# A change to a kernel

A Trainium2 kernel in raw Bass. Each change is traced through the code before it is run; then its result is given, and at the end why.

## The inputs

From the reference program:

~~~python
D_MODEL = 1024
BATCH = 1
SEQ = 256
DEPTH = 2
N_HEADS = 8
HEAD_DIM = D_MODEL // N_HEADS
ROT_DIM = HEAD_DIM // 4
ROPE_THETA = 500000.0
D_FF = ((8 * D_MODEL // 3 + 255) // 256) * 256
MOBA_BLOCK = 256
MOBA_TOPK = 3
MOBA_Q_CHUNK = 64
SB_Q_BLOCK = 128
N_A_LAYERS = DEPTH // 2
N_B_LAYERS = DEPTH - N_A_LAYERS
DEEPNORM_ALPHA = (2.0 * DEPTH) ** 0.25
DEEPNORM_BETA = (8.0 * DEPTH) ** -0.25
LN_EPS = 1e-5
N_SUB = 3
NEG_INF = -1e30
kernel_name = 'yoco_moba_stickbreak_macaron_deepnorm_adaln'
_drawn_inputs = setup_inputs
def setup_inputs(seed: int = 0) -> dict:
    key = jax.random.key(seed)
    ks = jax.random.split(key, 14)
    d, f = D_MODEL, D_FF
    nrm = jax.random.normal
    return {
        'x': nrm(ks[0], (BATCH, SEQ, d), jnp.float32),
        'c': nrm(ks[1], (BATCH, d), jnp.float32),
        'w_ada': nrm(ks[2], (DEPTH, d, 3 * N_SUB * d), jnp.float32) * (0.1 * d ** -0.5),
        'b_ada': nrm(ks[3], (DEPTH, 3 * N_SUB * d), jnp.float32) * 0.01,
        'ln_g': 1.0 + 0.02 * nrm(ks[4], (DEPTH, N_SUB, d), jnp.float32),
        'ln_b': 0.02 * nrm(ks[5], (DEPTH, N_SUB, d), jnp.float32),
        'w_ffn_in': nrm(ks[6], (DEPTH, 2, d, 2 * f), jnp.float32) * d ** -0.5,
        'w_ffn_out': nrm(ks[7], (DEPTH, 2, f, d), jnp.float32) * (f ** -0.5 * DEEPNORM_BETA),
        'w_qkv_a': nrm(ks[8], (N_A_LAYERS, d, 3 * d), jnp.float32) * d ** -0.5,
        'w_q_b': nrm(ks[9], (N_B_LAYERS, d, d), jnp.float32) * d ** -0.5,
        'w_kv_ada': nrm(ks[10], (d, 2 * d), jnp.float32) * (0.1 * d ** -0.5),
        'b_kv_ada': nrm(ks[11], (2 * d,), jnp.float32) * 0.01,
        'w_kv_b': nrm(ks[12], (d, 2 * d), jnp.float32) * d ** -0.5,
        'w_o': nrm(ks[13], (DEPTH, d, d), jnp.float32) * (d ** -0.5 * DEEPNORM_BETA),
    }
def setup_inputs(seed=0):
    import zlib
    import numpy as np
    out = dict(_drawn_inputs(seed))
    spreads = {}
    factors = {'b_ada': 8.0, 'b_kv_ada': 8.0}
    for name, (base, spread) in spreads.items():
        noise = np.random.default_rng([zlib.crc32(name.encode()), seed]).standard_normal(out[name].shape)
        drawn = base * np.exp(spread * noise) if base else spread * noise
        out[name] = __import__('jax').numpy.asarray(drawn.astype(out[name].dtype))
    for name, factor in factors.items():
        out[name] = (out[name] * factor).astype(out[name].dtype)
    return out
~~~

## The kernel

This version passes the check below. Parts that the changes do not touch are left out, as marked.

~~~python
from contextlib import ExitStack
import numpy as np
import concourse.bass as bass
from concourse import mybir
F32 = mybir.dt.float32
F32R = mybir.dt.float32r
BF16 = mybir.dt.bfloat16
ACT = mybir.ActivationFunctionType
ALU = mybir.AluOpType
AX = mybir.AxisListType
P = 128
D = 1024
SEQ = 256
KT = D // P
TT = SEQ // P
HEADS = 8
# ... lines 17 to 19 left out
STEPS = DFF // 256
# ... lines 21 to 24 left out
CH = 2048
RAW = 5
STAGED = 8
SPL = 5
MODS = 9
# ... lines 30 to 33 left out
N_QKV = N_FFN[0] + FFN_CHUNKS
N_WO = [N_QKV + 12, 0]
N_FFN[1] = N_WO[0] + 4
N_KV = N_FFN[1] + FFN_CHUNKS
N_FFN[2] = N_KV + 8
N_Q = N_FFN[2] + FFN_CHUNKS
N_WO[1] = N_Q + 4
N_FFN[3] = N_WO[1] + 4
N_ALL = N_FFN[3] + FFN_CHUNKS
KV = 2
ORDER = [(0, 0), (0, 1), (0, 3), (0, 4), (0, 6), (0, 7), (0, 2), (0, 5),
# ... lines 45 to 47 left out
BIAS_AT = [{0: 0, KV: MODS, 1: MODS + 2}[layer] + j for layer, j in ORDER]
def unit(layer, j):
    return ORDER.index((layer, j))
H_OF = [(unit(0, 0), unit(0, 1), None),
# ... lines 52 to 54 left out
        (unit(1, 0), unit(1, 1), None),
        (unit(1, 3), unit(1, 4), 3),
        (unit(1, 6), unit(1, 7), 4)]
GATE_OF = [unit(0, 2), unit(0, 5), unit(0, 8), unit(1, 2), unit(1, 5), unit(1, 8)]
# ... lines 59 to 66 stand in the diff
C_ALL = 768
NORM_OF_FFN = [0, 2, 3, 5]
LAST_CHUNK = [N_FFN[0] + FFN_CHUNKS - 1, N_WO[0] + 3, N_FFN[1] + FFN_CHUNKS - 1,
              N_FFN[2] + FFN_CHUNKS - 1, N_WO[1] + 3, N_FFN[3] + FFN_CHUNKS - 1]
# ... lines 71 to 108 left out
    loads, last, found = [0] * 4, [0] * 4, {}
    for u in range(2, UNITS):
        for row in range(8):
# ... lines 112 to 116 left out
ROW_AT = row_places()
FREED_BY = {unit(KV, 0): 1, unit(1, 3): 2, unit(1, 8): 4}
def build(nc, x, c, w_ada, b_ada, ln_g, ln_b, w_ffn_in, w_ffn_out, w_qkv_a, w_q_b,
          w_kv_ada, b_kv_ada, w_kv_b, w_o, consts, out):
    ctx = ExitStack()
    with ctx:
        def sb(name, shape, dt=F32):
            return ctx.enter_context(nc.sbuf_tensor(name, shape, dt))
        def sem(name):
            return ctx.enter_context(nc.semaphore(name))
        raw = sb("raw", [P, RAW, CH])
        w_hi = sb("w_hi", [P, SPL, CH], F32R)
        w_lo = sb("w_lo", [P, SPL, CH], F32R)
        ada = sb("ada", [P, 2, 1024])
        acc = sb("acc", [P, 1024])
        x_sb = sb("x_sb", [P, TT, D])
        hT_hi = sb("hT_hi", [P, KT, SEQ], F32R)
        hT_lo = sb("hT_lo", [P, KT, SEQ], F32R)
# ... lines 135 to 137 left out
        tmp = sb("tmp", [P, 1536])
        h_full = sb("h_full", [P, KT, P])
        gate = sb("gate", [P, D])
        g_row = sb("g_row", [P, D])
        b_row = sb("b_row", [P, D])
        qT = sb("qT", [P, HEADS, SEQ])
        kT = sb("kT", [P, HEADS, SEQ])
        v_sb = sb("v_sb", [P, TT, D])
        cst = sb("cst", [P, C_ALL])
        modT = sb("modT", [P, UNITS, KT])
        coef = sb("coef", [P, len(H_OF), 2, KT])
        rowsT = sb("rowsT", [P, 256])
        cond = sb("cond", [P, 8])
        total = sb("total", [P, 2 * TT])
        nmean = sb("nmean", [P, TT])
        sq = sb("sq", [P, TT])
        sd = sb("sd", [P, TT])
        rstd = sb("rstd", [P, TT])
# ... lines 156 to 160 left out
        eps_t = sb("eps_t", [P, 1])
        mx = sb("mx", [P, HEADS, 2])
        nmx = sb("nmx", [P, HEADS, 2])
        rs = sb("rs", [P, HEADS, 2])
# ... lines 165 to 171 stand in the diff
        strict = cst[:, C_STRICT:C_STRICT + P]
        keep = cst[:, C_KEEP:C_KEEP + P]
        ident_b, causal_b, strict_b = (masks[:, i, :] for i in range(3))
        cos_t = [cst[:, C_COS + ROT * t:C_COS + ROT * (t + 1)] for t in range(TT)]
        sin_t = [cst[:, C_SIN + ROT * t:C_SIN + ROT * (t + 1)] for t in range(TT)]
        silu_t = [tmp[:, 1024:1280], tmp[:, 0:256]]
        a_full = [tmp[:, 1280:1536], tmp[:, 256:512]]
        prob = tmp[:, 0:768].rearrange("p (j t) -> p j t", j=2)
        stick = tmp[:, :].rearrange("p (j t) -> p j t", j=4)
        sp_t = gate[:, 0:768].rearrange("p (j t) -> p j t", j=2)
        q_tok = [h_full[:, 4 * t:4 * t + 4, :].rearrange("p k n -> p (k n)") for t in range(TT)]
        rope_cos = [tmp[:, 1024 + 256 * t:1152 + 256 * t].rearrange("p (g r) -> p g r", g=4) for t in range(TT)]
        rope_sin = [tmp[:, 1152 + 256 * t:1280 + 256 * t].rearrange("p (g r) -> p g r", g=4) for t in range(TT)]
        z = qT[:, :, :].rearrange("p (t h) s -> p t (h s)", t=TT)
        ada_rows = [ada[:, 0, :], ada[:, 1, :], z[:, 0, :], z[:, 1, :]]
        h_fulls = [h_full[:, :, :], tmp[:, 0:1024].rearrange("p (k t) -> p k t", k=KT)]
        psum = ctx.enter_context(nc.psum_tensor("psum", [P, 8, 512], F32))
        gu = [psum[:, 0, :], psum[:, 1, :]]
        misc = [psum[:, 2, :], psum[:, 3, :]]
        misc2 = psum[:, 2:4, :].rearrange("p b n -> p (b n)")
        y = [psum[:, 4 + i, :] for i in range(4)]
        y_tok = [psum[:, 4 + 2 * t:6 + 2 * t, :].rearrange("p b n -> p (b n)") for t in range(TT)]
        raw_in = [sem(f"raw_in{i}") for i in range(RAW)]
        w_hi_ready = sem("w_hi_ready")
# ... lines 196 to 203 stand in the diff
        acc_steps = sem("acc_steps")
        sums_hi_ready = sem("sums_hi_ready")
        sums_lo_ready = sem("sums_lo_ready")
        unit_out = sem("unit_out")
# ... lines 208 to 210 left out
        x_in = [sem(f"x_in{t}") for t in range(TT)]
# ... lines 212 to 216 left out
        rows_ready = sem("rows_ready")
# ... lines 218 to 223 left out
        coef_ready = sem("coef_ready")
# ... lines 225 to 233 left out
        head_kept = sem("head_kept")
# ... lines 235 to 253 left out
        yT_lo_ready = sem("yT_lo_ready")
# ... lines 255 to 264 left out
        def ada_view(w):
            return w.rearrange("(p k) n -> p k n", k=8)
        def inner_chunk(slot, w, start, half):
            to = slot.rearrange("p (k g n) -> p k g n", k=4, g=2)
            rows = rows_by_tile(w)[:, 4 * half:4 * half + 4, :]
            return [(to[:, :, g, :], rows[:, :, start + g * DFF:start + g * DFF + 256]) for g in range(2)]
        def columns_chunk(slot, w, start, half):
            to = slot.rearrange("p (k n) -> p k n", k=4)
            rows = rows_by_tile(w)[:, 4 * half:4 * half + 4, start:start + 512]
            return [(to[:, 2 * i:2 * i + 2, :], rows[:, 2 * i:2 * i + 2, :]) for i in range(2)]
        def rows_chunk(slot, w, start):
# ... lines 276 to 283 stand in the diff
            return w_hi[:, SPLIT[n][0], :]
        def lo_of(n):
            return w_lo[:, SPLIT[n][0], :]
        @block.sync
        def _(sp):
# ... lines 289 to 296 stand in the diff
                w_in, w_out = w_ffn_in[f // 2, f % 2], w_ffn_out[f // 2, f % 2]
                for s in range(STEPS):
                    n = IN_PAIR[f][s]
                    for half in range(2):
# ... lines 301 to 305 left out
                    if f == 0 and s == 2:
                        sp.dma_start(cst[:, P:], consts[:, P:]).then_inc(cst_in, 16)
# ... lines 308 to 312 left out
                        load(n + half, columns_chunk(slot_of(n + half), w, start, half))
            def load_wo(layer):
                for j in range(4):
                    n = N_WO[layer] + j
# ... lines 317 to 349 stand in the diff
            load_wo(0)
            load_ffn(1)
            load_pairs(KV_PAIRS, w_kv_b, (D, 0, 512, D + 512))
            load_ffn(2)
# ... lines 354 to 356 left out
            for t in range(TT):
                for half in range(2):
                    sp.wait_ge(x_ready, 2 * 5 + 2 * t + half + 1)
                    cols = slice(half * (D // 2), (half + 1) * (D // 2))
                    sp.dma_start(out[0, t * P:(t + 1) * P, cols], x_sb[:, t, cols]).then_inc(out_done, 16)
            sp.wait_ge(out_done, 64)
        @block.gpsimd
        def _(pool):
            def load_unit(u):
                layer, j = ORDER[u]
                w, b = (w_kv_ada, b_kv_ada) if layer == KV else (w_ada[layer], b_ada[layer])
                if u in GATE_OF:
# ... lines 369 to 371 left out
                    nc.gpsimd.memset(gate[:, :], 0.0).then_inc(gate_cleared, 1)
                    pool.wait_ge(gate_cleared, g + 1)
                    pool.dma_start(gate[0:1, :], b[j * D:(j + 1) * D].rearrange("(a n) -> a n", a=1))\
                        .then_inc(bias_in, 16)
# ... lines 376 to 383 stand in the diff
                        .then_inc(ada_in[place], 16)
            for u in range(STAGED // 4, UNITS):
                load_unit(u)
        sums_hi, sums_lo = (h[:, 0:4, :].rearrange("p k t -> p (k t)") for h in (hT_hi, hT_lo))
# ... lines 388 to 391 left out
        def step_bank(f, s, t):
            return misc[t] if (f, s) == (0, 1) else gu[t]
        def unit_turned(f, s):
            return FIRST_UNIT[f] is not None and s % 2 == 0 and 1 < s < STEPS - 1
        def inner_bank(f, s, t):
            bank = gu[t] if s == STEPS - 1 or (f, s) == (0, 0) or (t == 0 and unit_turned(f, s)) else misc[t]
# ... lines 398 to 406 left out
        def turn_place(i, t, k):
# ... lines 408 to 410 left out
            else:
                bank, at = ((misc + y[0:2]) if t == 0 else (y[2:4] + misc))[pair], (k % 2) * P
            return bank[:, at:at + P]
        def value_bank(layer, h):
            return (misc if layer == 0 and h < 4 else gu)[h % 2][:, 0:SEQ]
# ... lines 416 to 427 left out
        def _(act):
            def split_hi(n):
                act.wait_ge(raw_in[n % RAW], 32 * (n // RAW + 1))
                if SPLIT[n][1] is not None:
                    act.wait_ge(w_used, used(SPLIT[n][1]))
                nc.scalar.activation(hi_of(n), slot_of(n), ACT.Copy).then_inc(w_hi_ready, 1)
# ... lines 434 to 488 left out
            def keep_unit(u, tiles=KT):
                act.wait_ge(unit_out, u - 1)
                for k in range(tiles):
                    src = misc[k // 4][:, (k % 4) * P:(k % 4 + 1) * P]
# ... lines 493 to 495 left out
            def gate_hi(i, last_use):
                act.wait_ge(w_used, used(last_use))
                act.wait_ge(acc_steps, MORE_STEPS + 8 * GATE_OF[i] + 8)
                nc.scalar.activation(sums_hi, acc[:, :], ACT.Copy).then_inc(sums_hi_ready, 1)
# ... lines 500 to 508 left out
            def h_pair(i, t, half):
                act.wait_ge(turned, turned_count(i, t, half))
                act.wait_ge(coef_ready, coef_count(i, half))
# ... lines 512 to 544 left out
            def keep_yT(layer, h):
                act.wait_ge(pv_ready, HEADS * layer + h + 1)
                nc.scalar.activation(yT_part(h, 0), value_bank(layer, h), ACT.Copy).then_inc(yT_hi_ready, 1)
            def keep_values(n, t, group):
                wait_tile(act, n, t)
                nc.scalar.activation(v_sb[:, t, 512 * group:512 * group + 512], gu[t], ACT.Copy).then_inc(tile_kept, 1)
# ... lines 551 to 553 left out
            def keep_heads(n, t, side, group, scale=1.0):
                act.wait_ge(tile_turned, tile_count(TURNED, n, t))
                nc.scalar.activation(side[:, 4 * group:4 * group + 4, t * P:(t + 1) * P],
                                     misc[t].rearrange("p (g t) -> p g t", g=4), ACT.Copy, scale=scale)\
                  .then_inc(head_kept, 1)
# ... lines 559 to 561 left out
            for r, w in enumerate((ln_g, ln_b)):
                act.dma_start(tmp[0:48, r * P:(r + 1) * P], w.rearrange("l s (k p) -> (l s k) p", p=P))\
                   .then_inc(rows_in, 16)
            for block_, row, b, first, rows in ((0, 0, b_ada[0], 0, 72), (0, 72, b_kv_ada, 0, 8),
                                                (1, 0, b_kv_ada, 8, 8), (1, 8, b_ada[1], 0, 72)):
                act.dma_start(tmp[row:row + rows, (2 + block_) * P:(3 + block_) * P],
                              b.rearrange("(k p) -> k p", p=P)[first:first + rows, :]).then_inc(rows_in, 16)
            act.wait_ge(c_in, 16)
            nc.scalar.activation(cond[:, :], cond[:, :], ACT.Silu).then_inc(cond_ready, 1)
            act.wait_ge(rows_turned, 1)
            nc.scalar.activation(rowsT[:, :], misc[1][:, 0:256], ACT.Copy).then_inc(rows_ready, 1)
            split_hi(0)
            for half in range(2):
                for t in range(TT):
# ... lines 576 to 582 stand in the diff
            n = N_QKV
            q0, k0, q1, k1, v0, v1 = QKV_PAIRS
            def soft_exp(h):
                act.wait_ge(nmax_ready, h + 1)
# ... lines 587 to 592 left out
            def keep_probT(h):
                act.wait_ge(probT_ready, h + 1)
                nc.scalar.activation(qT[:, h, :], y[2 + h % 2][:, 0:SEQ], ACT.Copy)
                nc.scalar.activation(kT[:, h, 0:P], y[2 + h % 2][:, SEQ:384], ACT.Copy).then_inc(probT_kept, 1)
# ... lines 597 to 600 left out
            keep_heads(q0, 0, qT, 0)
            split_hi(n + 4)
            keep_tile(k0, 0)
            keep_heads(q0, 1, qT, 0)
            split_hi(n + 5)
            keep_tile(k0, 1)
            keep_heads(k0, 0, kT, 0)
# ... lines 608 to 610 left out
            keep_heads(k0, 1, kT, 0)
# ... lines 612 to 614 left out
            keep_heads(q1, 0, qT, 1)
# ... lines 616 to 694 left out
            def stick_logs(h):
                act.wait_ge(z_ready, h + 1)
                if h >= 4:
                    act.wait_ge(pv_ready, HEADS + h - 3)
# ... lines 699 to 718 left out
            keep_heads(q1, 0, qT, 1, SCALE)
            split_hi(N_WO[1] + 2)
            keep_tile(q1, 1)
            for h in range(2, HEADS + 3):
                if h < HEADS:
                    stick_logs(h)
                if h <= HEADS + 1:
                    stick_weights(h - 2)
                if h == 2:
                    keep_heads(q1, 1, qT, 1, SCALE)
# ... lines 729 to 734 left out
                if h > HEADS:
                    split_hi(N_WO[1] + h - 6)
            split_hi(N_WO[1] + 5)
# ... lines 738 to 744 left out
        def _(dve):
            steps = [0]
            def own(instruction):
                steps[0] += 1
                instruction.then_inc(dve_step, 1)
                dve.wait_ge(dve_step, steps[0])
            def split_lo(n):
# ... lines 752 to 768 stand in the diff
                if q == 0 and 0 in rows:
                    if u == 2:
                        dve.wait_ge(start_sums, 2)
                    else:
                        dve.wait_ge(unit_out, u - 2)
                for r in rows:
                    place, loads, _ = ROW_AT[u, 2 * q + r]
                    part = ada_rows[place]
                    dve.wait_ge(ada_in[place], 16 * loads)
                    factor = cond[:, 2 * q + r:2 * q + r + 1]
                    if q == 0 and r == 0:
                        if u not in GATE_OF:
                            nc.vector.tensor_scalar(acc[:, :], part, factor, None, ALU.mult)\
                              .then_inc(acc_steps, 1)
                            continue
                        dve.wait_ge(bias_in, 16 * GATE_OF.index(u) + 16)
                        base = gate[:, :]
                    else:
                        dve.wait_ge(acc_steps, MORE_STEPS + 8 * u + 2 * q + r)
                        base = acc[:, :]
                    nc.vector.scalar_tensor_tensor(out=acc[:, :], in0=part, scalar=factor, in1=base,
# ... lines 790 to 799 stand in the diff
            def coefficients(i):
                shift, scale, norm_i = H_OF[i]
                dve.wait_ge(mod_ready, kept(scale))
                a, b = coef[:, i, 0, :], coef[:, i, 1, :]
                both = modT[:, shift:scale + 1, :]
                own(nc.vector.tensor_tensor(both, both, biasT[:, BIAS_AT[shift]:BIAS_AT[scale] + 1, :], ALU.add))
                if norm_i is None:
                    nc.vector.tensor_copy(b, modT[:, shift, :])
                    nc.vector.tensor_scalar_add(a, modT[:, scale, :], 1.0).then_inc(coef_ready, 1)
                    return
                g_t = lnT[:, 0, norm_i * KT:(norm_i + 1) * KT]
                b_t = lnT[:, 1, norm_i * KT:(norm_i + 1) * KT]
                own(nc.vector.scalar_tensor_tensor(out=b, in0=modT[:, scale, :], scalar=1.0, in1=b_t,
                                                   op0=ALU.add, op1=ALU.mult))
                own(nc.vector.tensor_tensor(b, b, modT[:, shift, :], ALU.add))
                nc.vector.scalar_tensor_tensor(out=a, in0=modT[:, scale, :], scalar=1.0, in1=g_t,
                                               op0=ALU.add, op1=ALU.mult).then_inc(coef_ready, 1)
            def inner(f, s, t):
# ... lines 818 to 820 left out
                nc.vector.tensor_tensor(a_full[t], step_bank(f, s, t)[:, 256:512], silu_t[t], ALU.mult).then_inc(a_ready, 1)
# ... lines 822 to 825 left out
            def ffn(f, operands, norm_before=None):
                n, i, first_unit = N_FFN[f], NORM_OF_FFN[f], FIRST_UNIT[f]
                def quarter(s, t):
                    at = 2 * s + t - 1
                    if at >= 16:
                        for row in ((0, 1, 2), (3, 4, 5), (6, 7), ())[at - 16]:
                            accumulate(GATE_OF[i], row // 2, (row % 2,))
# ... lines 833 to 886 left out
            def h_pair(i, t, half):
                dve.wait_ge(turned, turned_count(i, t, half))
                dve.wait_ge(coef_ready, coef_count(i, half))
# ... lines 890 to 906 left out
            def residual(i, t, half):
# ... lines 908 to 911 left out
                cols = slice(half * (D // 2), (half + 1) * (D // 2))
# ... lines 913 to 916 left out
            def mean(t):
                nc.vector.tensor_scalar(nmean[:, t:t + 1], total[:, 2 * t:2 * t + 1], total[:, 2 * t + 1:2 * t + 2],
                                        -1.0 / D, ALU.add, ALU.mult).then_inc(mean_ready, 1)
            def normalise(i, t):
                dve.wait_ge(sd_ready, 2 * i + t + 1)
                own(nc.vector.reciprocal(rstd[:, t:t + 1], sd[:, t:t + 1]))
                for half in range(2):
                    part = z[:, t, half * (D // 2):(half + 1) * (D // 2)]
                    nc.vector.tensor_scalar(part, part, nmean[:, t:t + 1], rstd[:, t:t + 1],
                                            ALU.add, ALU.mult).then_inc(xn_ready, 1)
            def x_scaled(i, t):
                dve.wait_ge(ln_row_in, 32 * (i + 1))
                dve.wait_ge(xn_ready, 4 * i + 2 * t + 2)
                nc.vector.tensor_tensor(x_sb[:, t, :], z[:, t, :], g_row[:, :], ALU.mult).then_inc(x_scaled_done, 1)
            def x_shifted(i, t):
                dve.wait_ge(x_scaled_done, 2 * i + t + 1)
                nc.vector.tensor_tensor(x_sb[:, t, :], x_sb[:, t, :], b_row[:, :], ALU.add).then_inc(x_ready, 1)
# ... lines 934 to 946 left out
            def last_norm(i):
                def centred(t):
                    nc.vector.scalar_tensor_tensor(out=x_sb[:, t, :], in0=z[:, t, :], scalar=nmean[:, t:t + 1],
                                                   in1=g_row[:, :], op0=ALU.add, op1=ALU.mult).then_inc(centre_done, 1)
                def scaled(t):
                    dve.wait_ge(sd_ready, 2 * i + t + 1)
                    own(nc.vector.reciprocal(rstd[:, t:t + 1], sd[:, t:t + 1]))
                    dve.wait_ge(centre_done, t + 1)
                    for half in range(2):
                        cols = slice(half * (D // 2), (half + 1) * (D // 2))
                        nc.vector.scalar_tensor_tensor(out=x_sb[:, t, cols], in0=x_sb[:, t, cols],
                                                       scalar=rstd[:, t:t + 1], in1=b_row[:, cols],
                                                       op0=ALU.mult, op1=ALU.add).then_inc(x_ready, 1)
# ... lines 960 to 973 left out
            def keep_yT(layer, h):
                dve.wait_ge(yT_hi_ready, HEADS * layer + h + 1)
                nc.vector.tensor_tensor(yT_part(h, 1), value_bank(layer, h), yT_part(h, 0).bitcast(F32),
                                        ALU.subtract).then_inc(yT_lo_ready, 1)
            nc.vector.memset(eps_t[:, :], EPS)
            nc.vector.memset(neg_ones[:, :], -1.0)
            nc.vector.memset(one[:, :], 1.0)
# ... lines 981 to 1003 stand in the diff
            n = N_QKV
            q0, k0, q1, k1, v0, v1 = QKV_PAIRS
            def rope(pair, t):
# ... lines 1007 to 1014 left out
                nc.vector.tensor_tensor(rope_cos[t], x_rot, cos_t[t].unsqueeze(1).to_broadcast(wide), ALU.mult)
                own(nc.vector.tensor_tensor(rope_sin[t], x_rot, sin_t[t].unsqueeze(1).to_broadcast(wide), ALU.mult))
                nc.vector.tensor_tensor(to[:, :, 0:half], rope_cos[t][:, :, 0:half], rope_sin[t][:, :, half:ROT], ALU.subtract)
                nc.vector.tensor_tensor(to[:, :, half:ROT], rope_cos[t][:, :, half:ROT], rope_sin[t][:, :, 0:half], ALU.add)\
                  .then_inc(rope_done, 1)
            def soft_max(h):
                dve.wait_ge(score_ready, h + 1)
                nc.vector.reduce_max(mx[:, h, 0:1], y[h % 2][:, 0:P], AX.X)
                own(nc.vector.reduce_max(mx[:, h, 1:2], y[h % 2][:, P:384], AX.X))
                nc.vector.tensor_scalar(nmx[:, h, :], mx[:, h, :], -SCALE, None, ALU.mult).then_inc(nmax_ready, 1)
            def soft_scale(h):
                dve.wait_ge(exp_done, h + 1)
                own(nc.vector.reciprocal(rinv[:, h, :], rs[:, h, :]))
                nc.vector.tensor_scalar(prob[:, h % 2, 0:P], prob[:, h % 2, 0:P], rinv[:, h, 0:1], None, ALU.mult)
                nc.vector.tensor_scalar(prob[:, h % 2, P:384], prob[:, h % 2, P:384], rinv[:, h, 1:2], None,
                                        ALU.mult).then_inc(prob_ready, 1)
            gate_unit = GATE_OF[1]
# ... lines 1032 to 1106 left out
            coefficients(4)
# ... lines 1108 to 1118 left out
            n, gate_unit = N_Q, GATE_OF[4]
            split_lo(n + 2)
            accumulate(gate_unit, 0)
# ... lines 1122 to 1124 left out
            split_lo(N_WO[1])
            def stick_sums(h):
# ... lines 1127 to 1129 left out
                own(nc.vector.scalar_tensor_tensor(out=sp_t[:, h % 2, :], in0=y[h % 4][:, 0:384], scalar=0.0,
                                                   in1=stick[:, h % 4, :], op0=ALU.max, op1=ALU.add))
                nc.vector.tensor_tensor(sp_t[:, h % 2, 0:P], sp_t[:, h % 2, 0:P], keep, ALU.mult)
                nc.vector.tensor_tensor(sp_t[:, h % 2, SEQ:384], sp_t[:, h % 2, SEQ:384], keep, ALU.mult)\
                  .then_inc(keepsum_ready, 1)
            for h in range(HEADS + 3):
                if h < HEADS:
                    stick_sums(h)
                if h < 2:
# ... lines 1139 to 1155 stand in the diff
            last_norm(5)
        @block.tensor
        def _(pe):
            def three(dst, stat, mov, start, stop):
                (s_hi, s_lo), (m_hi, m_lo) = stat, mov
                nc.tensor.matmul(dst, s_hi, m_hi, start=start, stop=False)
                nc.tensor.matmul(dst, s_hi, m_lo, start=False, stop=False)
                return nc.tensor.matmul(dst, s_lo, m_hi, start=False, stop=stop)
# ... lines 1164 to 1177 left out
            def turn_x(i, t):
                for k in range(KT):
                    last = nc.tensor.transpose(turn_place(i, t, k), x_sb[:, t, k * P:(k + 1) * P], ident)
                last.then_inc(turned, 2)
            def turn_unit(u):
                pe.wait_ge(acc_steps, MORE_STEPS + 8 * u + 8)
                for k in range(KT):
                    last = nc.tensor.transpose(misc[k // 4][:, (k % 4) * P:(k % 4 + 1) * P],
                                               acc[:, k * P:(k + 1) * P], ident)
                last.then_inc(unit_out, 1)
            def spread_gate(i):
                pe.wait_ge(sums_lo_ready, i + 1)
                for half in range(2):
                    cols = slice(half * 512, (half + 1) * 512)
                    nc.tensor.matmul(misc[half], neg_ones_r[:, :], sums_hi[:, cols], start=True, stop=False)
                    last = nc.tensor.matmul(misc[half], neg_ones_r[:, :], sums_lo[:, cols], start=False, stop=True)
                last.then_inc(unit_out, 1)
            def stay_busy(times):
                for _ in range(times):
                    nc.tensor.matmul(gu[0][:, 0:256], zeros[:, 0:P], zeros[:, :], start=True, stop=True)
            def wide(n, t, h=None, between=(None, None)):
                at_k, other = between
                for k in range(KT):
# ... lines 1201 to 1207 left out
                    last = three(gu[t], h_tok(k, t), w_half(n, k), k == 0, k == KT - 1)
# ... lines 1209 to 1212 left out
            def half_tile(s, t, half):
                n = IN_PAIR[0][s]
                pe.wait_ge(w_lo_ready, half_of(n, half) + 1)
                for k in range(4 * half, 4 * half + 4):
                    if k % 2 == 0:
                        pe.wait_ge(h_lo_ready, split_count(0, t, k // 2))
                    last = three(step_bank(0, s, t), h_tok(k, t), w_half(n, k), k == 0, k == KT - 1)
                if t == 1:
# ... lines 1221 to 1239 stand in the diff
                    for j in range(2):
                        hi, lo = operand(j, t)
                        m, dst = w_rows(n, j, half), y[2 * t + half]
                        nc.tensor.matmul(dst, hi, m[0], start=first and j == 0, stop=False)
                        nc.tensor.matmul(dst, hi, m[1], start=False, stop=False)
                        end = nc.tensor.matmul(dst, lo, m[0], start=False, stop=last and j == 1)
                return end
            def last_rows(chunks, operands, ready, i, between=None):
                for half in range(2):
                    for c in (1, 2):
# ... lines 1250 to 1253 left out
                        if half == 0 and c == 1 and between is not None:
                            between()
# ... lines 1256 to 1264 left out
            def lead(n, i):
                wide(n, 0, H_AFTER_NORM[i], between=(6, lambda: turn_normed(i, 1)))
# ... lines 1267 to 1275 left out
            def ffn(f, norm_before=None):
                first_unit, h, pairs = FIRST_UNIT[f], H_OF_FFN[f], IN_PAIR[f]
                if f == 0:
# ... lines 1279 to 1290 left out
                    add_rows(o, inner(0), 1, first=True).then_inc(w_used, 1)
# ... lines 1292 to 1300 left out
                for s in range(2 if f == 0 else 1, STEPS):
# ... lines 1302 to 1325 left out
                    add_rows(o, inner(s - 1), 1, first=s == 1).then_inc(w_used, 1)
# ... lines 1327 to 1330 left out
                last_rows([out_chunk(f, s) for s in steps], [inner(s) for s in steps],
                          lambda c, t: inner_done(f, STEPS - 3 + c, t), i,
                          between=lambda: turn_inner(f, STEPS - 1, 1))
            def turn_tile(n, t):
# ... lines 1335 to 1339 left out
                if count > 2:
                    pe.wait_ge(head_kept, count - 2)
                for g in range(4):
                    last = nc.tensor.transpose(misc[t][:, g * P:(g + 1) * P], q_tok[t][:, g * P:(g + 1) * P], ident)
                last.then_inc(tile_turned, 1)
            def project(n, t, between=(None, None)):
                pe.wait_ge(tile_kept, 2 * PROJECTIONS.index(n) - 2 + t + 1)
                wide(n, t, between=between)
            def weigh_values(layer, h, first, second):
                if layer == 0:
                    pe.wait_ge(probT_kept, h + 1)
                if h >= 2:
                    pe.wait_ge(yT_lo_ready, HEADS * layer + h - 1)
                dst = value_bank(layer, h)
                nc.tensor.matmul(dst, v_sb[:, 0, h * DH:(h + 1) * DH], first, start=True, stop=False)
                nc.tensor.matmul(dst[:, P:SEQ], v_sb[:, 1, h * DH:(h + 1) * DH], second, start=False, stop=True)\
# ... lines 1356 to 1358 left out
            def output_rows(layer, j, tiles=(0, 1)):
                pe.wait_ge(yT_lo_ready, HEADS * layer + 2 * j + 2)
                pe.wait_ge(w_lo_ready, N_WO[layer] + j + 1)
                for t in tiles:
# ... lines 1363 to 1371 stand in the diff
            for r in range(2):
                last = nc.tensor.transpose(misc[1][:, 48 * r:48 * r + 48], tmp[0:48, r * P:(r + 1) * P],
                                           ident[0:48, 0:48])
            for block_ in range(2):
                last = nc.tensor.transpose(misc[1][:, 96 + 80 * block_:176 + 80 * block_],
# ... lines 1377 to 1404 stand in the diff
                if h >= 2:
                    pe.wait_ge(exp_done, h - 1)
                s = y[h % 2]
                nc.tensor.matmul(s[:, 0:P], qT[:, h, 0:P], kT[:, h, 0:P], start=True, stop=False)
                nc.tensor.matmul(s[:, 0:P], ident_b, causal_b, start=False, stop=True)
                nc.tensor.matmul(s[:, P:384], qT[:, h, P:SEQ], kT[:, h, :], start=True, stop=False)
# ... lines 1411 to 1454 left out
            pe.wait_ge(head_kept, 8)
# ... lines 1456 to 1491 left out
            pe.wait_ge(head_kept, 12)
# ... lines 1493 to 1496 left out
            project(q1, 0, between=(3, lambda: (turn_tile(q0, 0), turn_tile(q0, 1))))
            def stick_scores(h):
                pe.wait_ge(head_kept, 12 + 2 * (h // 4) + 2)
                s = y[h % 4]
                nc.tensor.matmul(s[:, 0:SEQ], kT[:, h, 0:P], qT[:, h, :], start=True, stop=True)
                nc.tensor.matmul(s[:, SEQ:384], kT[:, h, P:SEQ], qT[:, h, P:SEQ], start=False, stop=True,
                                 skip_group_check=True).then_inc(z_ready, 1)
            def stick_log_weights(h):
                pe.wait_ge(keepsum_ready, h + 1)
                s, first, second = y[h % 4], sp_t[:, h % 2, 0:SEQ], sp_t[:, h % 2, SEQ:384]
                for dst, stat, mov in ((s[:, 0:SEQ], tri, first), (s[:, P:SEQ], neg_ones[:, :], second),
                                       (s[:, SEQ:384], tri, second), (s[:, 0:P], ident_b, strict_b),
                                       (s[:, SEQ:384], ident_b, strict_b)):
                    last = nc.tensor.matmul(dst, stat, mov, start=False, stop=True, skip_group_check=True)
                last.then_inc(stick_ready, 1)
            for h in range(HEADS + 3):
                if h < HEADS:
                    stick_scores(h)
                if h == 1:
                    project(q1, 1, between=(4, lambda: turn_tile(q1, 0)))
                if h == 2:
                    turn_tile(q1, 1)
                if 2 <= h <= HEADS + 1:
                    stick_log_weights(h - 2)
                if h == 3:
                    pe.wait_ge(tile_kept, tile_count(PROJECTIONS, q1, 1))
                if h >= 3:
# ... lines 1524 to 1532 stand in the diff
def shape_constants():
    row, col = np.arange(P)[:, None], np.arange(P)[None, :]
    a = np.zeros((P, C_ALL), np.float32)
    a[:, C_ID:C_ID + P] = row == col
    a[:, C_TRI:C_TRI + P] = np.where(row >= col, -1.0, 0.0)
    a[:, C_CAUSAL:C_CAUSAL + P] = np.where(col > row, -1e30, 0.0)
    a[:, C_STRICT:C_STRICT + P] = np.where(row >= col, -1e30, 0.0)
    a[:, C_KEEP:C_KEEP + P] = row < col
    half = ROT // 2
    freq = np.power(np.float32(500000.0), -np.arange(half, dtype=np.float32) * np.float32(2.0) / np.float32(ROT))
    angle = np.arange(SEQ, dtype=np.float32)[:, None] * freq.astype(np.float32)[None, :]
    for t in range(TT):
# ... lines 1545 to 1548 left out
def kernel(**inputs):
# ... lines 1550 to 1560 left out
    args.append(nc.dram_tensor("out", (1, SEQ, D), F32, kind="ExternalOutput").ap())
# ... lines 1562 to 1564 left out
~~~

## The check

Each version is built for the chip and then run in the instruction-level simulator with its race detector on. The run must end, and the outputs must be finite and agree with the reference within bounds. A version can fail by a data race, a semaphore race, a deadlock, NaN or inf, wrong values, a read of memory that it has not written, or a refusal by the build. The simulator fills memory that was never written with NaN and refuses most reads of bytes that still belong to an earlier tile.

## Change 1, to the kernel above

~~~diff
--- before.py
+++ after.py
@@ -59,8 +59,8 @@
 def kept(u):
     return sum(v not in GATE_OF for v in range(2, u + 1))
 FIRST_UNIT = [unit(0, 3), unit(KV, 0), unit(1, 3), None]
-START_PRODUCTS = (32, 28, 16)
-MORE_STEPS = 8
+START_PRODUCTS = (24, 36, 16)
+MORE_STEPS = 1
 GATE_W = [0.5, 1.0, 0.5, 0.5, 1.0, 0.5]
 C_ID, C_TRI, C_CAUSAL, C_STRICT, C_KEEP, C_COS, C_SIN = (
     0, 128, 256, 384, 512, 640, 704)
@@ -165,7 +165,7 @@
         rinv = sb("rinv", [P, HEADS, 2])
         lnT = rowsT[:, 0:96].rearrange("p (r n) -> p r n", r=2)
         biasT = rowsT[:, 96:256].rearrange("p (u k) -> p u k", k=KT)
-        acc0 = tmp[:, 1024:1536]
+        acc0 = tmp[:, 512:1536]
         ident = cst[:, C_ID:C_ID + P]
         tri = cst[:, C_TRI:C_TRI + P]
         causal = cst[:, C_CAUSAL:C_CAUSAL + P]
@@ -196,8 +196,7 @@
         w_lo_ready = sem("w_lo_ready")
         w_used = sem("w_used")
         ada_in = [sem(f"ada_in{i}") for i in range(4)]
-        staged_in = [sem(f"staged_in{i}") for i in range(STAGED + 2)]
-        staged_used = sem("staged_used")
+        staged_in = [sem(f"staged_in{i}") for i in range(STAGED + 1)]
         start_sums = sem("start_sums")
         bias_in = sem("bias_in")
         gate_cleared = sem("gate_cleared")
@@ -276,8 +275,11 @@
             to = slot.rearrange("p (j n) -> p j n", j=2)
             return [(to[:, j:j + 1, :], rows_by_tile(w[start + j * P:start + (j + 1) * P, :])) for j in range(2)]
         def staged(m):
-            place = (qT, kT, v_sb)[m % 4][:, :, :].rearrange("p a n -> p (a n)") if m % 4 < 3 else raw[:, 4, :]
-            return place.rearrange("p (r n) -> p r n", r=4)
+            if m < 3:
+                return (qT, kT, v_sb)[m][:, :, :].rearrange("p a n -> p (a n)").rearrange("p (k n) -> p k n", k=2)
+            if m < 7:
+                return raw[:, m - 2, :].rearrange("p (k n) -> p k n", k=2)
+            return ada[:, :, :]
         def slot_of(n):
             return raw[:, n % RAW, :]
         def hi_of(n):
@@ -289,8 +291,8 @@
             def load(n, parts):
                 if n >= RAW:
                     sp.wait_ge(w_lo_ready, n - RAW + 1)
-                elif n == 4:
-                    sp.wait_ge(acc_steps, 24)
+                elif n >= 1:
+                    sp.wait_ge(acc_steps, 2 * (n + 2) + 2)
                 for dst, src in parts:
                     sp.dma_start(dst, src).then_inc(raw_in[n % RAW], 16)
             def load_ffn(f):
@@ -317,33 +319,25 @@
                     load(n, rows_chunk(slot_of(n), w_o[layer], 256 * j))
             sp.dma_start(cond[:, :], c.rearrange("a (p k) -> p (a k)", k=8)).then_inc(c_in, 16)
             def load_staged(m):
-                unit_, rows, cols = m // 2 % 2, 4 * (m % 2), m // 4
-                src = ada_view(w_ada[0])[:, rows:rows + 4, D * unit_ + 512 * cols:D * unit_ + 512 * cols + 512]
-                if m >= 4:
-                    sp.wait_ge(acc_steps, 4 * (m - 3))
-                if m % 4 < 3:
+                src = ada_view(w_ada[0])[:, 2 * (m % 4):2 * (m % 4) + 2, D * (m // 4):D * (m // 4 + 1)]
+                if m < STAGED - 1:
                     sp.dma_start(staged(m), src).then_inc(staged_in[m], 16)
                 else:
-                    sp.dma_start(staged(m)[:, 0:2, :], src[:, 0:2, :]).then_inc(staged_in[m], 16)
-                    sp.dma_start(staged(m)[:, 2:4, :], src[:, 2:4, :]).then_inc(staged_in[8 + m // 4], 16)
+                    sp.dma_start(staged(m)[:, 0, :], src[:, 0, :]).then_inc(staged_in[m], 16)
+                    sp.dma_start(staged(m)[:, 1, :], src[:, 1, :]).then_inc(staged_in[m + 1], 16)
             def load_first(n):
                 load(n, inner_chunk(slot_of(n), w_ffn_in[0, 0], 256 * (n % 2), n // 2))
             def load_x(t):
                 sp.dma_start(x_sb[:, t, :], x[0, t * P:(t + 1) * P, :]).then_inc(x_in[t], 16)
+            load_first(0)
             load_staged(0)
-            load_staged(1)
             sp.dma_start(cst[:, 0:P], consts[:, 0:P]).then_inc(cst_in, 16)
+            for m in range(1, STAGED):
+                load_staged(m)
             load_x(0)
-            load_first(0)
-            load_staged(2)
             load_x(1)
-            load_staged(3)
             load_first(1)
-            load_staged(4)
-            load_staged(5)
-            load_staged(6)
             load_first(2)
-            load_staged(7)
             load_first(3)
             load_ffn(0)
             load_pairs(QKV_PAIRS, w_qkv_a[0], (0, D, 512, D + 512, 2 * D, 2 * D + 512))
@@ -376,8 +370,6 @@
                 for row in range(8):
                     place, _, free = ROW_AT[u, row]
                     pool.wait_ge(acc_steps, free if free else MORE_STEPS + 16)
-                    if (u, row) == (2, 2):
-                        pool.wait_ge(staged_used, 1)
                     if row == 2 and u in FREED_BY:
                         pool.wait_ge(x_scaled_done, 2 * FREED_BY[u] + 2)
                     pool.dma_start(ada_rows[place], ada_view(w)[:, row, j * D:(j + 1) * D])\
@@ -576,7 +568,7 @@
                     h_half(0, t, half)
                 if half == 0:
                     split_hi(1)
-                    split_hi(2)
+            split_hi(2)
             split_hi(3)
             ffn(0)
             norm(0, ACT.Exp, N_QKV + 2)
@@ -752,17 +744,23 @@
                 dve.wait_ge(w_hi_ready, n + 1)
                 nc.vector.tensor_tensor(lo_of(n), slot_of(n), hi_of(n).bitcast(F32), ALU.subtract)\
                   .then_inc(w_lo_ready, 1)
-            def start_rows(m, sums, first, first_step):
+            def start_rows(m):
+                sums = acc0 if m < 4 else acc[:, :]
                 dve.wait_ge(staged_in[m], 16)
-                for r in range(4):
-                    if m % 4 == 3 and r == 2:
-                        dve.wait_ge(staged_in[8 + m // 4], 16)
-                    row = 4 * (m % 2) + r
-                    factor, src = cond[:, row:row + 1], staged(m)[:, r, :]
-                    if first and r == 0:
+                for r in range(2):
+                    factor, src = cond[:, 2 * (m % 4) + r:2 * (m % 4) + r + 1], staged(m)[:, r, :]
+                    if m % 4 == 0 and r == 0:
                         nc.vector.tensor_scalar(sums, src, factor, None, ALU.mult).then_inc(acc_steps, 1)
                         continue
-                    dve.wait_ge(acc_steps, first_step + r)
+                    dve.wait_ge(acc_steps, 2 * m + r)
+                    if (m, r) == (STAGED - 1, 1):
+                        dve.wait_ge(staged_in[STAGED], 16)
+                        for half in range(2):
+                            cols = slice(512 * half, 512 * half + 512)
+                            nc.vector.scalar_tensor_tensor(out=sums[:, cols], in0=src[:, cols], scalar=factor,
+                                                           in1=sums[:, cols], op0=ALU.mult, op1=ALU.add)\
+                              .then_inc(acc_steps, 1)
+                        return
                     nc.vector.scalar_tensor_tensor(out=sums, in0=src, scalar=factor, in1=sums,
                                                    op0=ALU.mult, op1=ALU.add).then_inc(acc_steps, 1)
             def accumulate(u, q, rows=(0, 1)):
@@ -790,10 +788,11 @@
                                                    op0=ALU.mult, op1=ALU.add).then_inc(acc_steps, 1)
             def start_coefficients(half):
                 dve.wait_ge(start_sums, half + 1)
-                cols, sums = slice(4 * half, 4 * half + 4), misc[0] if half == 0 else y[2]
-                nc.vector.tensor_tensor(coef[:, 0, 1, cols], sums[:, 0:4], biasT[:, BIAS_AT[0], cols], ALU.add)
-                nc.vector.tensor_tensor(coef[:, 0, 0, cols], sums[:, 8:12], coef[:, 0, 0, cols], ALU.add)\
-                  .then_inc(coef_ready, 1)
+                cols = slice(4 * half, 4 * half + 4)
+                if half == 0:
+                    nc.vector.tensor_tensor(coef[:, 0, 1, :], misc[0][:, 0:8], biasT[:, BIAS_AT[0], :], ALU.add)
+                nc.vector.tensor_tensor(coef[:, 0, 0, cols], misc[half][:, 8 + 4 * half:12 + 4 * half],
+                                        coef[:, 0, 0, cols], ALU.add).then_inc(coef_ready, 1)
             def gate_lo(i):
                 dve.wait_ge(sums_hi_ready, i + 1)
                 nc.vector.tensor_tensor(sums_lo, acc[:, :], sums_hi.bitcast(F32), ALU.subtract).then_inc(sums_lo_ready, 1)
@@ -981,23 +980,20 @@
             nc.vector.memset(zeros[:, :], 0.0).then_inc(set_up, 1)
             dve.wait_ge(cond_ready, 1)
             dve.wait_ge(cond_ready, 1)
-            start_rows(0, acc0, True, 0)
-            start_rows(1, acc0, False, 4)
-            dve.wait_ge(rows_ready, 1)
-            own(nc.vector.tensor_scalar_add(coef[:, 0, 0, :], biasT[:, BIAS_AT[1], :], 1.0))
-            start_rows(2, acc[:, 0:512], True, 8)
             split_lo(0)
-            start_rows(3, acc[:, 0:512], False, 12)
-            start_coefficients(0)
+            for m in range(STAGED):
+                start_rows(m)
+                if m == 5:
+                    dve.wait_ge(rows_ready, 1)
+                    own(nc.vector.tensor_scalar_add(coef[:, 0, 0, :], biasT[:, BIAS_AT[1], :], 1.0))
+            for half in range(2):
+                start_coefficients(half)
             for t in range(TT):
                 h_half(0, t, 0)
             split_lo(1)
-            start_rows(5, acc0, True, 16)
-            split_lo(2)
-            start_rows(7, acc[:, 512:1024], True, 20)
-            start_coefficients(1)
             for t in range(TT):
                 h_half(0, t, 1)
+            split_lo(2)
             split_lo(3)
             ffn(0, (1,))
             norm(0)
@@ -1139,17 +1135,16 @@
                     x_shifted(3, h)
                 if h >= 3:
                     keep_yT(1, h - 3)
-                if h == 1:
-                    accumulate(gate_unit, 1)
-                if h in (4, 5, 7, 8):
-                    accumulate(gate_unit, 2 + h // 6, (h - 7 if h > 6 else h - 4,))
+                if h in (1, 3, 6):
+                    accumulate(gate_unit, (h + 1) // 2)
+                if h in (2, 5):
+                    split_lo(N_WO[1] + (h + 1) // 3)
+                if h > HEADS:
+                    split_lo(N_WO[1] + h - 6)
+                if h == 7:
+                    coefficients(6)
                 if h == 8:
                     gate_lo(4)
-                if h >= HEADS:
-                    split_lo(N_WO[1] + h - 7)
-                if h == 9:
-                    coefficients(6)
-            split_lo(N_WO[1] + 4)
             split_lo(N_WO[1] + 5)
             norm(4)
             ffn(3, (), norm_before=4)
@@ -1221,19 +1216,10 @@
                     last.then_inc(w_used, 1)
                 elif half == 1:
                     last.then_inc(first_tile, 1)
-            def sum_staged(m, dst, first):
-                pe.wait_ge(staged_in[m], 16)
-                for r in range(4):
-                    row = 4 * (m % 2) + r
-                    for k in range(4):
-                        last = nc.tensor.matmul(dst[:, k:k + 1], staged(m)[:, r, k * P:(k + 1) * P],
-                                                cond[:, row:row + 1], start=first and r == 0 and k == 0, stop=True,
-                                                skip_group_check=True)
-                last.then_inc(staged_used, 1)
-            def sum_start(sums, dst, first=False):
-                for k in range(4):
+            def sum_start(sums, dst, tiles, first=False):
+                for k in tiles:
                     last = nc.tensor.matmul(dst[:, k:k + 1], sums[:, k * P:(k + 1) * P], one[:, :],
-                                            start=first and k == 0, stop=True, skip_group_check=True)
+                                            start=first and k == tiles[0], stop=True, skip_group_check=True)
                 return last
             def add_rows(n, operand, t, halves=(0, 1), first=False, last=False):
                 for half in halves:
@@ -1363,9 +1349,9 @@
                     end = add_rows(N_WO[layer] + j, heads_pair(j), t, first=j == 0)
                 if t == 1:
                     end.then_inc(w_used, 1)
-            def output_end(layer, between=None):
+            def output_end(layer):
                 last_rows([N_WO[layer] + j for j in (1, 2, 3)], [heads_pair(j) for j in (1, 2, 3)],
-                          lambda c, t: pe.wait_ge(yT_lo_ready, HEADS * layer + 4 + 2 * c), 3 * layer + 1, between)
+                          lambda c, t: pe.wait_ge(yT_lo_ready, HEADS * layer + 4 + 2 * c), 3 * layer + 1)
             pe.wait_ge(set_up, 1)
             pe.wait_ge(cst_in, 16)
             pe.wait_ge(rows_in, 96)
@@ -1377,28 +1363,24 @@
                                            tmp[0:80, (2 + block_) * P:(3 + block_) * P], ident[0:80, 0:80])
             last.then_inc(rows_turned, 1)
             pe.wait_ge(rows_ready, 1)
+            stay_busy(START_PRODUCTS[0])
             pe.wait_ge(acc_steps, 8)
-            sum_start(acc0, misc[0][:, 0:4], True)
+            sum_start(acc0, misc[0][:, 0:8], range(KT), True)
+            stay_busy(START_PRODUCTS[1])
+            pe.wait_ge(acc_steps, 16)
+            sum_start(acc, misc[0][:, 8:16], range(4)).then_inc(start_sums, 1)
             pe.wait_ge(x_in[0], 16)
             turn_x(0, 0)
-            stay_busy(START_PRODUCTS[0])
+            pe.wait_ge(acc_steps, 17)
+            sum_start(acc, misc[1][:, 8:16], range(4, KT), True).then_inc(start_sums, 1)
             pe.wait_ge(x_in[1], 16)
             turn_x(0, 1)
-            stay_busy(START_PRODUCTS[1])
-            pe.wait_ge(acc_steps, 16)
-            sum_start(acc, misc[0][:, 8:12]).then_inc(start_sums, 1)
             stay_busy(START_PRODUCTS[2])
             for t in range(TT):
                 half_tile(0, t, 0)
-            sum_staged(4, y[2][:, 0:4], True)
-            sum_staged(6, y[2][:, 8:12], False)
-            pe.wait_ge(coef_ready, 1)
-            half_tile(1, 0, 0)
-            pe.wait_ge(acc_steps, 20)
-            sum_start(acc0, y[2][:, 0:4])
-            pe.wait_ge(acc_steps, 24)
-            sum_start(acc[:, 512:1024], y[2][:, 8:12]).then_inc(start_sums, 1)
-            half_tile(1, 1, 0)
+            pe.wait_ge(coef_ready, 2)
+            for t in range(TT):
+                half_tile(1, t, 0)
             ffn(0)
             def scores(h):
                 pe.wait_ge(head_kept, 4 * (h // 4) + 4)
@@ -1524,9 +1506,10 @@
                     pe.wait_ge(weight_ready, h - 2)
                     weigh_values(1, h - 3, stick[:, (h - 3) % 4, 0:SEQ], stick[:, (h - 3) % 4, SEQ:384])
             output_rows(1, 0)
+            pe.wait_ge(head_kept, 16)
+            spread_gate(4)
             output_rows(1, 1, (0,))
-            pe.wait_ge(head_kept, 16)
-            output_end(1, lambda: spread_gate(4))
+            output_end(1)
             ffn(3, 4)
 _INS = ["x", "c", "w_ada", "b_ada", "ln_g", "ln_b", "w_ffn_in", "w_ffn_out", "w_qkv_a", "w_q_b",
         "w_kv_ada", "b_kv_ada", "w_kv_b", "w_o"]
~~~

### Trace

1. Hunks in order.
- Constants: `START_PRODUCTS` becomes (24, 36, 16) and `MORE_STEPS` goes 8 to 1.
- `acc0` becomes tmp[:, 512:1536].
- `staged_in` has 9 semaphores and `staged_used` is removed.
- `staged(m)` maps to qT, kT, v_sb, raw[1..4], ada.
- `load` waits `2 * (n + 2) + 2` for n = 1..4.
- `load_staged` and the SP issue order change.
- Pool loses its `staged_used` wait.
- ACT's `split_hi(2)` moves after both halves.
- `start_rows` does two rows per call.
- `start_coefficients` reads misc[0] and misc[1].
- The DVE start sequence, and its stick-loop `accumulate`, `split_lo` and `coefficients(6)`, are rescheduled.
- PE loses `sum_staged`; `sum_start` takes `tiles`; `output_end` loses `between`.
- The PE start order changes, and `spread_gate(4)` moves before `output_rows(1, 1, (0,))`.

2. Step counts. m = 0: r = 0 gives 1 and r = 1 waits 1, giving 2. m = 3 ends at 8. m = 4, r = 0 starts acc, giving 9. m = 7: r = 0 waits 14 and gives 15; r = 1 waits 15, then two halves give 16 and 17. The first `accumulate(2, 0)` adds 18, and its r = 1 waits `MORE_STEPS + 8 * u + 2 * q + r` = 1 + 16 + 0 + 1 = 18. `turn_unit(2)` waits 25 = 17 + 8. The totals agree.

3. Are the sums the right ones? The source is rows 2*(m%4) and the next, columns D*(m//4) onward. So m = 0..3 is unit (0,0) into acc0 and m = 4..7 is unit (0,1) into acc. The factor is cond[:, 2*(m%4)+r], the matching row. Shapes are [P, 2, 1024] on both sides for each m: qT 8*256 = 2048, v_sb 2*1024, raw slot 2048, ada 2*1024. For m = 7, row 0 posts staged_in[7] and row 1 posts staged_in[8]. DVE waits for each before its row, one DMA per semaphore, 16 each.

4. Do the FFN loads overwrite raw slots still being read? staged(3) is raw[1], finished at step 8; load 1 waits 2*3+2 = 8. staged(4), raw[2]: 10 and 10. staged(5), raw[3]: 12 and 12. staged(6), raw[4]: 14 and 14. Slot 0 holds no staged rows, so `load_first(0)` may go first. It is two DMAs, 32, which is what `split_hi(0)` waits for.

5. `ada` and z (= qT) are reloaded by Pool, and the `staged_used` wait is gone. That wait covered PE's reads of staged bytes, and `sum_staged`, the only PE reader printed, is gone too. DVE's last read of ada is step 17, and Pool's first load waits `MORE_STEPS + 16` = 17. The `free` values are computed in left-out lines, and nothing printed contradicts them.

6. acc0 in tmp. The row DMAs use columns 0:256 and 256:512, ending exactly where acc0 starts. h_fulls[1] is tmp[:, 0:1024], overlapping 512:1024. Its writers in `h_half` are left out, but the printed `h_pair` form waits for coef_ready. coef_ready follows start_sums >= 1, and that increment sits on a PE matmul issued after all reads of acc0. The Trainium skill (the TensorE page) says matmuls complete in program order, so the reads are over.

7. PSUM bits at the start. `sum_start(acc0, misc[0][:, 0:8], range(KT), True)` starts at k = 0 only, clearing bank 2; columns 1..7 then find clear bits and overwrite. `sum_start(acc, misc[0][:, 8:16], range(4))` has no start; columns 8..11 are still clear, since only gu[0] is written between. The third call has tiles 4..7, starts at k = 4, and writes misc[1] columns 12..15. DVE reads `misc[half][:, 8 + 4 * half:12 + 4 * half]`: misc[0][8:12], then misc[1][12:16]. The Trainium skill (the PSUM page) makes the clear bank-wide, but the old rows in misc[1] were copied before rows_ready, for which PE waits.

8. Does PE read acc while DVE writes it? At step 16 PE reads acc[:, 0:512] while DVE writes 512:1024. Tiles 4..7 wait for 17. The next writer of acc, `accumulate(2, 0)`, keeps its start_sums >= 2 wait.

9. Bank overlap with DVE. `start_coefficients(0)` reads bank 2 while PE may write bank 3 or transpose x. `half_tile(1, t, 0)` writes misc[t], and PE now waits coef_ready >= 2 first, after both reads. Where x is turned for i = 0 is in left-out lines of `turn_place`. Old PE code kept live sums in misc[0] across turn_x, and overwrote misc[1] in `half_tile(1, 1, 0)` before h half 1 was read. That rules out misc[0], and rules out misc[1] for the second half. Whether misc[1] holds a first-half tile is not shown.

10. Start-up cycle? DVE's `split_lo(0)` now stands before all rows. It needs ACT's `split_hi(0)`, hence rows_ready, hence PE's transposes: set_up (already given by DVE), cst_in, rows_in. cst is issued on SP after load_first(0) and staged 0, neither of which waits. All staged and x loads precede the first waiting load (1). No cycle. ACT order is split_hi 1, half 1, split_hi 2, 3; DVE order is split_lo 1, half 1, split_lo 2, 3. They match.

11. coef ordering. The `+ 1.0` write of coef[:, 0, 0, :] comes after rows_ready with `own`, before either half adds. The full shift row is written in half 0 just before the op that increments coef_ready. ACT can read shift columns 0:8 safely, and half 1 changes only scale columns 4:8.

12. Stick loop. `accumulate` runs at h = 1, 3, 6 with q = 1, 2, 3, after q = 0 earlier, so all eight rows are done before `gate_lo(4)` at h = 8. split_lo: h = 2 gives +1, h = 5 gives +2, h = 9 gives +3, h = 10 gives +4, then +5. None is skipped or repeated. ACT issues +2 before its loop, +3 and +4 at 9 and 10, then +5. Could DVE at h = 5 block ACT? No: ACT has passed split_hi(+2) before `stick_logs(2)`.

13. `coefficients(6)` at h = 7 waits mod_ready for unit (1,7). ORDER's tail is left out. That wait previously stood at h = 9 with no PE unit turn printed between, so the moved wait meets the same supply. No other coefficients call lies between.

14. `spread_gate(4)` now follows output_rows(1, 0). It writes misc after head_kept >= 16, when ACT's last misc copies are done; value_bank(1, h) is gu, and output rows go to y. sums_lo_ready 5 comes from gate_lo at h = 8, which does not need PE's output rows by any printed line. `split_hi(+5)` needs the use of N_WO[1], released by output_rows(1, 0) before the spread. `output_end(layer)` loses its default argument; the layer 0 call is left out, and the old default suits a bare call.

15. Weighing: every printed count, slot and bank closes. The riskiest new access is the second scale sum in misc[1], written near the x transposes and later overwritten by half_tile(1, 1, 0). It is closed on the later side by `pe.wait_ge(coef_ready, 2)`; its neighbour `turn_place` is only partly visible. The forecast is a pass.

Verdict before the run: it passes the check (chance of passing: 84 in 100).

### Result

The version passed the check. It also gave the right result on a Trainium2 chip.

## Why change 1 passed

A near version failed with a data race:

~~~text
PsumBankConflict: PSUM bank conflict (core 0): DVE READ(psum) and the earlier PE WRITE(psum) both use PSUM bank 2, partitions 0-31, and nothing orders them: the earlier instruction is PE instruction #88 and engine DVE is only synchronized with PE instructions through #76.
Prior Instruction I-4441 :  PE Matmult out=[dt.float32@psum_set+1039:[[4096, 128], [1, 1]]] in=[dt.float32@one_set:[[1, 128], [1, 1]], dt.float32@acc_set+896:[[1024, 128], [1, 128]]] start_tensor_calc=False stop_tensor_calc=True tile_size=(128, 128) tile_position=(0, 0)  update:S[start_sums]++1
[cut]
~~~

From that version to this one:

~~~diff
--- before.py
+++ after.py
@@ -790,6 +790,7 @@
                 dve.wait_ge(start_sums, half + 1)
                 cols = slice(4 * half, 4 * half + 4)
-                nc.vector.tensor_tensor(coef[:, 0, 1, cols], misc[0][:, cols], biasT[:, BIAS_AT[0], cols], ALU.add)
-                nc.vector.tensor_tensor(coef[:, 0, 0, cols], misc[0][:, 8 + 4 * half:12 + 4 * half],
+                if half == 0:
+                    nc.vector.tensor_tensor(coef[:, 0, 1, :], misc[0][:, 0:8], biasT[:, BIAS_AT[0], :], ALU.add)
+                nc.vector.tensor_tensor(coef[:, 0, 0, cols], misc[half][:, 8 + 4 * half:12 + 4 * half],
                                         coef[:, 0, 0, cols], ALU.add).then_inc(coef_ready, 1)
             def gate_lo(i):
@@ -1219,5 +1220,5 @@
                 for k in tiles:
                     last = nc.tensor.matmul(dst[:, k:k + 1], sums[:, k * P:(k + 1) * P], one[:, :],
-                                            start=first and k == 0, stop=True, skip_group_check=True)
+                                            start=first and k == tiles[0], stop=True, skip_group_check=True)
                 return last
             def add_rows(n, operand, t, halves=(0, 1), first=False, last=False):
@@ -1372,5 +1373,5 @@
             turn_x(0, 0)
             pe.wait_ge(acc_steps, 17)
-            sum_start(acc, misc[0][:, 8:16], range(4, KT)).then_inc(start_sums, 1)
+            sum_start(acc, misc[1][:, 8:16], range(4, KT), True).then_inc(start_sums, 1)
             pe.wait_ge(x_in[1], 16)
             turn_x(0, 1)
~~~

The easiest place to break is the start. DVE reads the first sums while PE is still producing the last four. `start_coefficients(0)` waits only for `start_sums` 1, then reads `misc[0][:, 0:8]` and columns 8 to 11 of the same bank. PE goes on to `turn_x(0, 0)` and tiles 4 to 7. The line that keeps this right is `sum_start(acc, misc[1][:, 8:16], range(4, KT), True)`: those tiles go to bank 3.

The near version sent them to `misc[0]`. The message's output `psum_set+1039` is bank 2 (1024) plus column 15, and `acc_set+896` is tile 7. DVE was ordered only through PE #76. Eight transposes and four matmuls later is #88, so #76 is the first `start_sums` increment. The DVE read is likely one of the two in `start_coefficients(0)`. Disjoint columns do not help. The PSUM page and the message both make bank and quadrant the unit of conflict.

Two more edits belong to the move. `start=first and k == tiles[0]` clears the bits of bank 3, where the earlier transposes had written. DVE reads `misc[half]` and takes all eight shift columns in half 0. On the later side, `pe.wait_ge(coef_ready, 2)` holds back `half_tile(1, t, 0)`.

The trace in hindsight. The forecast was right. Step 9 decided it: DVE reads bank 2 while PE may write bank 3, and `half_tile(1, t, 0)` waits for both reads. Step 7 settled the bank clear and columns 12 to 15. The trace never stated that the same four matmuls in `misc[0]` would collide, though its facts imply it. Step 5 (`free` values), step 6 (writers in `h_half`), step 9 (`turn_place` for the first x), step 13 (tail of ORDER) and step 14 (`split_hi(+5)` and `SPLIT`) rested on left-out lines. The pass settles for the checker the doubt whether an x transpose shares `misc[1]` unordered with the sums; the correct chip result shows no harm there.

To carry over. When a semaphore lets DVE read partial results while PE continues, check that every later PE write up to the next ordering wait goes to another PSUM bank or another quadrant, even where the columns are disjoint. When a sum moves to a new bank, check that its first matmul really carries the start flag for the tile range it is given.
